# A change to a kernel

A Trainium2 kernel in raw Bass. Each change is traced through the code before it is run; then its result is given, and at the end why.

## The inputs

From the reference program:

~~~python
D_MODEL = 1024
BATCH = 1
SEQ = 256
DEPTH = 2
PLE_DIM = 256
HEAD_DIM = 64
DIFF_HEADS = 4
DIFF_QK = 2 * HEAD_DIM
DIFF_V = 2 * HEAD_DIM
FOX_HEADS = 4
FOX_DIM = HEAD_DIM
RET_HEADS = 4
RET_DIM = HEAD_DIM
WA = DIFF_HEADS * DIFF_V
WB = FOX_HEADS * FOX_DIM
WC = RET_HEADS * RET_DIM
MIX_WIDTH = WA + WB + WC
IN_SIZES = (DIFF_HEADS * DIFF_QK, DIFF_HEADS * DIFF_QK, WA, WB, WB, WB, FOX_HEADS, WC, WC, WC, WC)
IN_COLS = sum(IN_SIZES)
Q_BLOCK = 128
RET_CHUNK = 128
RET_THETA = 10000.0
D_FF_DENSE = 2816
N_EXPERTS = 8
TOP_K = 2
D_FF_EXPERT = 3584
N_DENSE = (DEPTH + 1) // 2
N_MOE = DEPTH // 2
EPS = 1e-6
NEG_INF = -1e30
MEM_LEN = 256
GROUP_WIDTH = D_MODEL // 2
D_MIX = 3 * GROUP_WIDTH
MOBA_HEAD_DIM = 64
MOBA_HEADS = GROUP_WIDTH // MOBA_HEAD_DIM
MOBA_BLOCK = 256
MOBA_TOPK = 3
MOBA_Q_CHUNK = 16
HGRN_HEAD_DIM = 128
HGRN_HEADS = GROUP_WIDTH // HGRN_HEAD_DIM
HGRN_CHUNK = 64
MEM_HEAD_DIM = 128
MEM_HEADS = GROUP_WIDTH // MEM_HEAD_DIM
ROPE_THETA = 500000.0
def setup_inputs(seed=0):
    out = dict(first_inputs(seed))
    for name, value in second_inputs(seed + 1).items():
        if name != "x":
            out[name + "_2"] = value
    return out
def setup_inputs(seed=0):
    import zlib
    import numpy as np
    out = dict(_drawn_inputs(seed))
    spreads = {}
    factors = {'ple_norm': 3.995,
     'norm_g_2': 4.072,
     'moba_q_norm_2': 8.0,
     'moba_k_norm_2': 8.0,
     'hgrn_lb_logits_2': 3.449,
     'hgrn_o_norm_2': 6.394,
     'mem_norm_g_2': 8.0,
     'mem_q_norm_2': 8.0,
     'mem_k_norm_2': 8.0}
    for name, (base, spread) in spreads.items():
        noise = np.random.default_rng([zlib.crc32(name.encode()), seed]).standard_normal(out[name].shape)
        drawn = base * np.exp(spread * noise) if base else spread * noise
        out[name] = __import__('jax').numpy.asarray(drawn.astype(out[name].dtype))
    for name, factor in factors.items():
        out[name] = (out[name] * factor).astype(out[name].dtype)
    return out
~~~

## The kernel

This version passes the check below. Parts that the changes do not touch are left out, as marked.

~~~python
import math
from contextlib import ExitStack
import numpy as np
import concourse.bass as bass
from concourse import mybir
F32 = mybir.dt.float32
F32R = mybir.dt.float32r
BF16 = mybir.dt.bfloat16
I32 = mybir.dt.int32
U8 = mybir.dt.uint8
ALU = mybir.AluOpType
ACT = mybir.ActivationFunctionType
AX_X = mybir.AxisListType.X
P = 128
SEQ = 256
NT = SEQ // P
D = 1024
KB = D // P
LAYERS = 2
EPS = 1e-6
# ... lines 21 to 27 left out
CHUNK = 512
GROUPS = FF_EXPERT // CHUNK
G = 512
# ... lines 31 to 34 left out
HALF = KB * CHUNK // 2
RAW = 7
TAIL = 5
EXTRA = (3, 2)
PARTS = 3
# ... lines 40 to 46 left out
def expert_order():
    order = []
# ... lines 49 to 78 left out
    before = (s < q).astype(np.float32)
# ... lines 80 to 85 left out
def program(nc, io, out, cut=99):
    ctx = ExitStack()
    with ctx:
        place, top = {}, [(nc.sbuf_base + 31) // 32 * 32]
        def sb(name, shape, dt=F32, over=None, skip=0):
            size = int(np.prod(shape[1:])) * {U8: 1, BF16: 2}.get(dt, 4)
            if over is None:
                place[name] = top[0]
                top[0] += (size + 31) // 32 * 32
            else:
                place[name] = place[over] + skip
            return nc.alloc_sbuf_tensor_at(name, shape, dt, offset=place[name])
        def sem(name):
            return ctx.enter_context(nc.semaphore(name))
        raw = sb("raw", [P, RAW, HALF])
        high = sb("high", [P, PARTS, HALF], F32R)
        low = sb("low", [P, PARTS, HALF], F32R)
        h = sb("h", [P, NT, D])
        yf = sb("yf", [P, NT * DMIX])
        xn = yf[:, 0:NT * D].rearrange("p (t d) -> p t d", t=NT)
# ... lines 106 to 108 left out
        xT_hi = sb("xT_hi", [P, KB, SEQ], F32R)
        xT_lo = sb("xT_lo", [P, KB, SEQ], F32R)
        mem_rows = sb("mem_rows", [P, NT, D], over="raw", skip=6 * 4 * HALF)
        km_rows = sb("km_rows", [P, NT * G], over="raw", skip=5 * 4 * HALF)
        g_final = sb("g_final", [P, D], over="raw", skip=5 * 4 * HALF + 4 * NT * G)
# ... lines 114 to 125 left out
        ident = sb("ident", [P, P])
# ... lines 127 to 138 left out
        inv_rope = sb("inv_rope", [P, ROPE_HALF])
        pos_i = sb("pos_i", [P, NT], I32)
# ... lines 141 to 147 stand in the diff
        rinv = sb("rinv", [P, 8 * NT])
        routing = sb("routing", [P, 10, NT, N_EXPERTS])
# ... lines 150 to 156 stand in the diff
        xg_lo = sb("xg_lo", [P, KB, P], F32R, over="qT", skip=4096)
        yT_hi = sb("yT_hi", [P, KB2 - KB, SEQ], F32R, over="qT")
        yT_lo = sb("yT_lo", [P, KB2 - KB, SEQ], F32R, over="qT", skip=4096)
# ... lines 160 to 181 left out
        landed = [sem(f"slot{i}_landed") for i in range(RAW)]
        high_done, low_done, pieces_used = sem("high_parts_done"), sem("low_parts_done"), sem("pieces_used")
        high_rows = sem("high_rows_taken")
        first_in = sem("first_in")
        consts_in, p_in, route_in, mem_in = sem("consts_in"), sem("p_in"), sem("route_in"), sem("mem_in")
        final_in, out_written = sem("final_in"), sem("out_written")
        unit_full, unit_act, unit_dve = sem("unit_full"), sem("unit_taken_act"), sem("unit_taken_dve")
# ... lines 189 to 195 stand in the diff
        ret_scores, ret_weights, ret_pv = sem("ret_scores"), sem("ret_weights"), sem("ret_pv")
        out_taken, y_ready = sem("out_banks_taken"), sem("y_ready")
        mem_squares, mem_ready = sem("mem_squares_summed"), sem("mem_rows_ready")
        gates_in = sem("hgrn_gates_in")
        hid_high, hid_ready = sem("hidden_high_ready"), sem("hidden_ready")
        z_used, gate_used = sem("z_used"), sem("gate_used")
        hg_qk, hg_scores, hg_pv = sem("hg_qk_ready"), sem("hg_scores"), sem("hg_pv")
        hg_placed = sem("hg_scores_placed")
        members_ready, rank_max, route_ready = sem("members_ready"), sem("rank_max_ready"), sem("route_ready")
        moe_names = ("sel", "tfull", "thigh", "tfree", "silu", "hm", "y", "step")
        moe_sems = [{n: sem(f"moe{p}_{n}") for n in moe_names} for p in range(2)]
        moe_sems[0].update(high=high_done, low=low_done, used=pieces_used, landed=landed, ring=(0, RAW))
        moe_sems[1].update(ring=EXTRA, high=sem("high_parts_done_overflow"), low=sem("low_parts_done_overflow"),
                           used=sem("pieces_used_overflow"),
                           landed=[sem(f"slot{i}_landed_overflow") for i in range(RAW)])
        stream, pieces_of, piece_size = [], {}, []
# ... lines 212 to 228 left out
        def unit(key, owner, piece=None, on=None):
# ... lines 230 to 244 left out
        def deep(w, c0, n):
            src = cols_of(w, c0, n)
# ... lines 247 to 351 left out
        att_first, att_n, out_use = {}, 0, {}
# ... lines 353 to 362 left out
        for l in range(LAYERS):
# ... lines 364 to 368 left out
            out_use["wo2", l] = len(out_use)
        last_piece = {("wo", l): pieces_of["wo", l][-1] for l in range(LAYERS)}
        last_piece.update({("wo2", l): pieces_of["wo2", l][-1] for l in range(LAYERS)})
        last_piece["ffn", 0] = pieces_of["dd", FB_DENSE // 2 - 1][0]
        h_at = {key: n + 1 for n, key in enumerate([("wo", 0), ("ffn", 0), ("ple", 0), ("wo", 1), ("ffn", 1),
# ... lines 374 to 379 stand in the diff
            k, n = piece_size[piece]
            return tuple(x[:, part_slot[piece], 0:k * n].rearrange("p (k n) -> p k n", k=k) for x in (high, low))
        def bank_of(key):
            return bank[unit_bank[key]]
        def filled(eng, key):
            eng.wait_ge(*unit_signal[key])
        def emptied(eng, key):
            owner, n = unit_at[key]
            eng.wait_ge(unit_act if owner == "act" else unit_dve, n)
# ... lines 389 to 393 left out
        def norm_input(eng, name):
            if name in norm_src:
                eng.wait_ge(h_ready, h_at[norm_src[name]])
            else:
                eng.wait_ge(first_in, FIRST)
            return h
# ... lines 400 to 403 left out
        def att_operands(name, u):
# ... lines 405 to 407 left out
            rows = slice(64 * (u % 2), 64 * (u % 2) + 64)
# ... lines 409 to 444 left out
        def _(sp):
            for dst, src in first_loads[-1:]:
                sp.dma_start(dst, src).then_inc(first_in, 16)
            def stream_expert(e, s, first, at0, slots):
                for k, (what, j, half) in enumerate(EXPERT_ORDER):
                    slot = at0 + k % slots
                    sp.wait_ge(s["low"], first + PER_EXPERT * e + k - slots + 1)
                    if what == "down":
                        r0 = j * CHUNK + half * 2 * P
                        src = io["moe_w_down"][0][bass.ds(e, 1), r0:r0 + 2 * P, :].rearrange(
                            "e (k p) n -> p (e k) n", p=P)
                        dst = raw[:, slot, :].rearrange("p (k n) -> p k n", k=2)
                    else:
                        w = io["moe_w_gate" if what == "gate" else "moe_w_up"][0]
                        r0 = half * (D // 2)
                        src = w[bass.ds(e, 1), r0:r0 + D // 2, j * CHUNK:(j + 1) * CHUNK].rearrange(
# ... lines 461 to 474 left out
            for n, (piece, key, src) in enumerate(stream):
                if key == "moe":
# ... lines 477 to 493 left out
                        sp.wait_ge(moe_sems[1]["low"], RAW + N_EXPERTS * PER_EXPERT)
                    sp.dma_start(mem_rows[:, :, :], io["mem_2"][0].rearrange("(t p) d -> p t d", p=P)).then_inc(mem_in, 16)
                    sp.dma_start(g_final[:, :], io["final_norm"].partition_broadcast(P)).then_inc(final_in, 16)
# ... lines 497 to 506 left out
            sp.wait_ge(h_ready, h_at["wo2", 1])
# ... lines 508 to 510 left out
        def _(pe):
            def norm(name):
                pe.wait_ge(xn_ready, norm_no[name] + 1)
                turn_rows(("norm", name), xn, range(4))
# ... lines 515 to 523 left out
            def exact(dst, stationary, moving, start, stop):
                pe.matmul(dst, stationary[0], moving[0], start=start, stop=False)
                pe.matmul(dst, stationary[0], moving[1], start=False, stop=False)
                return pe.matmul(dst, stationary[1], moving[0], start=False, stop=stop)
            def x_parts(k, cols):
# ... lines 529 to 548 stand in the diff
                        free_bank(pe, keys[t])
                    ready(piece)
# ... lines 551 to 563 stand in the diff
                q, k, _ = att_operands(name, u)
                for t, (c0, n) in enumerate(att_shape(name)[2]):
                    if name == "memory":
# ... lines 567 to 680 left out
            def ret_score(l, u):
                if u >= 2:
                    pe.wait_ge(ret_weights, HEADS4 * l + u - 1)
                rows, blk = slice(64 * (u % 2), 64 * (u % 2) + 64), 6 + u // 2
# ... lines 685 to 688 left out
            def ret_values(l, w):
                pe.wait_ge(ret_weights, HEADS4 * l + w + 1)
                src = ret_w[:, w, :]
# ... lines 692 to 697 left out
            def mixed(l):
# ... lines 699 to 703 left out
                pe.wait_ge(out_taken, out_use["ret", l] + 1)
# ... lines 705 to 709 left out
            def accumulate(key, l, c, block):
# ... lines 711 to 713 left out
                for k in range(2):
                    kk = 2 * block + k
                    rows = (xT_hi, xT_lo) if kk < KB else (yT_hi, yT_lo)
                    for t in range(NT):
                        for j in range(2):
                            last = exact(bank[4 + 2 * t + j][:, :], [x[:, kk % KB, tok(t)] for x in rows],
                                         [x[:, k, j * CHUNK:(j + 1) * CHUNK] for x in w],
# ... lines 721 to 727 stand in the diff
                    pe.wait_ge(hid_ready, j + 1)
                    piece = pieces_of["dd", j][0]
                    ready(piece)
                    w = parts(piece)
                    for f in range(2):
                        for t in range(NT):
                            for c in range(2):
                                at0 = f * SEQ + t * P
                                last = exact(bank[4 + 2 * t + c][:, :], [x[:, j % 2, at0:at0 + P] for x in (hT_hi, hT_lo)],
                                             [x[:, f, c * CHUNK:(c + 1) * CHUNK] for x in w],
# ... lines 738 to 755 stand in the diff
                last.then_inc(unit_full, 1)
                turn_p(1)
# ... lines 758 to 766 left out
                pe.transpose(bank_of(("rank_max",))[0:1, 0:P], lone[:, 0:1], ident[:, :]).then_inc(unit_full, 1)
            def expert(e, s, first, is_first, is_last):
# ... lines 769 to 771 left out
                def product(what, j):
                    for half in range(2):
                        k = EXPERT_ORDER.index((what, j, half))
                        pe.wait_ge(s["low"], first + PER_EXPERT * e + k + 1)
# ... lines 776 to 787 left out
                        else:
                            w = [x[:, k % PARTS, :].rearrange("p (k n) -> p k n", k=4) for x in (high, low)]
                            dst = bank[(0 if what == "gate" else 2) + j % 2]
                            for i in range(4):
                                kk = 4 * half + i
# ... lines 793 to 852 left out
            def experts():
                router()
                emptied(pe, ("rank_max",))
                pe.wait_ge(out_taken, out_use["wo", 1] + 1)
                all_experts(moe_sems[0], moe_first)
                pe.wait_ge(route_ready, 1)
                over = pe.value_load(flag_i[0:1, 0:1], min_val=0, max_val=1)
                with pe.If(over > 0):
                    pe.wait_ge(moe_sems[0]["tfree"], 14 * N_EXPERTS)
                    pe.nop().then_inc(moe_sems[1]["used"], RAW)
                    all_experts(moe_sems[1], RAW)
# ... lines 864 to 875 left out
            def layer_embedding(l):
# ... lines 877 to 880 left out
                for j in range(2):
                    for t in range(NT):
                        key = ("pproj", l, j, t)
                        free_bank(pe, key)
                        for k in range(2):
                            last = exact(bank_of(key)[:, :], (pT_hi[:, k, tok(t)], pT_lo[:, k, tok(t)]),
# ... lines 887 to 895 stand in the diff
                pe.wait_ge(out_taken, out_use["hgrn", l])
                n = (LEVELS + 2) * l
# ... lines 898 to 925 left out
                                             start=False, stop=True)
                last.then_inc(hg_pv, 1)
# ... lines 928 to 936 stand in the diff
                if l == 0:
                    dense()
# ... lines 939 to 941 left out
            for l in range(LAYERS):
                km, vm = ([(name, l, t) for t in range(NT)] for name in ("km", "vm"))
# ... lines 944 to 960 left out
                pe.wait_ge(out_taken, out_use["wo2", l])
# ... lines 962 to 975 left out
        def _(act):
            served, split_no, high_no = [0], [0], [0]
            def split(piece):
# ... lines 979 to 983 left out
                act.activation(high[:, slot, 0:k * n], raw[:, raw_slot[piece], 0:k * n], ACT.Copy).then_inc(high_done, 1)
            def splits(done):
                while split_no[0] <= done + PARTS and split_no[0] != moe_first and split_no[0] < len(raw_slot):
                    split(split_no[0])
                    split_no[0] += 1
            def high_rows_of(key, dst, scales=None):
                filled(act, key)
                for k in range(2):
                    last = act.activation(dst[k], bank_of(key)[:, k * SEQ:(k + 1) * SEQ], ACT.Copy,
                                          scale=1.0 if scales is None else scales[k])
                last.then_inc(high_rows, 1)
            def serve(dst, src, func, scale=1.0, bias=0.0):
                served[0] += 1
                act.wait_ge(dve_asks, served[0])
                act.activation(dst, src, func, scale=scale, bias=bias).then_inc(act_answers, 1)
# ... lines 999 to 1018 stand in the diff
                for t in range(NT):
                    last = act.activation(kT[:, 4 * t:4 * t + 4, :].rearrange("p a b -> p (a b)"), mem_rows[:, t, :], ACT.Square,
                                          accum_out=mem_sum[:, t:t + 1])
                last.then_inc(mem_squares, 1)
                serve_sqrt(NT)
# ... lines 1024 to 1028 left out
            def take(key, dst, scale=1.0, src=None, func=ACT.Copy):
                filled(act, key)
                act.activation(dst, bank_of(key)[:, :] if src is None else src, func, scale=scale).then_inc(unit_act, 1)
# ... lines 1032 to 1042 left out
            def copy_turned(name, g):
# ... lines 1044 to 1048 left out
                act.activation(probsT[:, g % 2, 0:n], bank[2 + g % 2][:, 0:n], ACT.Copy).then_inc(att_copied, 1)
# ... lines 1050 to 1103 left out
            def gathered(s, full, banks):
                for a in range(2):
                    act.wait_ge(s["tfull"], full + a)
                    for k in range(4):
                        i = 4 * a + k
                        last = act.activation(xg_hi[:, i, :], bank[banks[a]][:, k * P:(k + 1) * P], ACT.Copy,
                                              scale=gcols[:, norm_gain["ffn", 1], i:i + 1])
                    last.then_inc(s["thigh"], 1)
            def expert(e, s, first, loads0, is_last):
                def copy(j):
                    x = hidden_at(j, is_last)
                    act.wait_ge(s["tfull"], 14 * e + x - 1)
                    act.activation(hT_hi[:, j % 2, :], bank[6 + x % 2][:, :], ACT.Copy).then_inc(s["thigh"], 1)
# ... lines 1117 to 1141 left out
                    expert(e, s, first, loads0, False)
                expert(N_EXPERTS - 1, s, first, loads0, True)
# ... lines 1144 to 1150 stand in the diff
                for i in range(2):
                    take(("qa", l, i), flat(qT, 2 * i, 2), 0.125)
                splits(pieces_of["ka", l][1])
                if l == 0:
                    serve(lbs[:, 1, 1, :], lbs[:, 1, 0, :], ACT.Sigmoid)
# ... lines 1156 to 1163 left out
                serve_sqrt(8)
                emptied(act, ("vgc", l, 1))
                act.activation(sg[:, :, :], sg[:, :, :], ACT.Silu).then_inc(gates_in, 1)
                splits(pieces_of["wo", l][0])
# ... lines 1168 to 1175 stand in the diff
                        filled(act, ("dg", j))
                        if j >= 2:
                            emptied(act, ("du", j - 2))
                        act.activation(gated[:, j % 2, :], bank_of(("dg", j))[:, :], ACT.Silu).then_inc(unit_act, 1)
# ... lines 1180 to 1183 left out
                        act.activation(hT_hi[:, j % 2, :], hm[:, j % 2, :], ACT.Copy).then_inc(hid_high, 1)
                        if j == 2:
# ... lines 1186 to 1192 stand in the diff
                    act.wait_ge(route_ready, 1)
                    all_experts(moe_sems[0], moe_first, moe_landed)
# ... lines 1195 to 1210 stand in the diff
                    mem_sums()
                for j in range(2):
                    splits(pieces_of["pg", l, j][0])
                    for t in range(NT):
                        n = (l * 2 + j) * NT + t
# ... lines 1216 to 1222 stand in the diff
            for l in range(LAYERS):
                if l == 0:
                    splits(pieces_of["km", l][0])
                norm_sums(("mix2", l))
# ... lines 1227 to 1230 left out
                act.wait_ge(gate_used, 4 * LAYERS)
# ... lines 1232 to 1271 left out
                for j in (0, 1, 4, 5):
                    rows = xT_hi if j < 4 else yT_hi
                    high_rows_of(("yT2", l, j), [rows[:, (2 * j + k) % KB, :] for k in range(2)])
                splits(pieces_of["z", l, 1][1])
                serve_sqrt(8)
                splits(pieces_of["wo2", l][1])
                for j in (2, 3):
# ... lines 1279 to 1285 stand in the diff
            def split(piece):
                k, n = piece_size[piece]
                slot, src = part_slot[piece], raw[:, raw_slot[piece], 0:k * n]
# ... lines 1289 to 1291 left out
            def splits(done):
                while split_no[0] <= done + PARTS and split_no[0] != moe_first and split_no[0] < len(raw_slot):
                    split(split_no[0])
                    split_no[0] += 1
            def low_rows_of(key, low_dst, high_src, scales=None):
                high_no[0] += 1
                dve.wait_ge(high_rows, high_no[0])
                for k in range(2):
                    src = bank_of(key)[:, k * SEQ:(k + 1) * SEQ]
# ... lines 1301 to 1307 left out
            def mark():
                mark_no[0] += 1
                return dve.tensor_copy(marks[:, mark_no[0]:mark_no[0] + 1], ident[:, 0:1])
            def link(ins):
                steps[0] += 1
                ins.then_inc(dve_step, 1)
                dve.wait_ge(dve_step, steps[0])
            def ask(ins):
                asked[0] += 1
                ins.then_inc(dve_asks, 1)
                dve.wait_ge(act_answers, asked[0])
            def rstd_ask(sums, n, scale):
                asked[0] += 1
                dve.tensor_scalar(stat[:, 0, 0:n], sums, scale, EPS, ALU.mult, ALU.add).then_inc(dve_asks, 1)
            def rstd_answer(n):
                dve.wait_ge(act_answers, asked[0])
                link(dve.reciprocal(stat[:, 1, 0:n], stat[:, 1, 0:n]))
            def rstd(sums, n, scale):
                rstd_ask(sums, n, scale)
                rstd_answer(n)
# ... lines 1328 to 1341 stand in the diff
                    last = dve.tensor_scalar(xn[:, t, :], src[:, t, :], stat[:, 1, t:t + 1], None, ALU.mult)
                last.then_inc(xn_ready, 1)
            def norm_low(name):
                gain = gcols[:, norm_gain[name], :]
                for j in range(4):
# ... lines 1347 to 1354 stand in the diff
                rstd(mem_sum[:, :], NT, 1.0 / D)
                for t in range(NT):
                    last = dve.tensor_scalar(mem_rows[:, t, :], mem_rows[:, t, :], stat[:, 1, t:t + 1], None, ALU.mult)
# ... lines 1358 to 1369 left out
            def take(key, dst, src=None):
                filled(dve, key)
                dve.tensor_copy(dst, bank_of(key)[:, :] if src is None else src).then_inc(unit_dve, 1)
            def flat(tensor, c0, n):
                return tensor[:, c0:c0 + n, :].rearrange("p a b -> p (a b)")
            def add_acc(key, l):
                dve.wait_ge(pieces_used, last_piece[key, l] + 1)
# ... lines 1377 to 1385 stand in the diff
                for t, (c0, n) in enumerate(att_shape(name)[2]):
                    i = u * NT + t
                    last = dve.tensor_reduce(negmax[:, i:i + 1], bank[g % 2][:, c0:c0 + n], AX_X, ALU.max, negate=True)
                last.then_inc(att_max, 1)
            def attention1(l):
# ... lines 1391 to 1393 left out
                for i in range(len(RUN1)):
                    if i == 4:
                        for t in range(NT):
# ... lines 1397 to 1399 left out
                            dve.tensor_copy(v[:, t, 512:768], bank_of(key)[:, 0:256]).then_inc(unit_dve, 1)
                    if i == 6:
                        key = ("forgetT", l)
                        filled(dve, key)
                        dve.tensor_scalar(fox[:, 0, :], bank_of(key)[0:HEADS4, 0:SEQ], bforget[:, l:l + 1], None,
                                          ALU.add).then_inc(unit_dve, 1)
# ... lines 1406 to 1512 left out
            def head_norm(buf, heads, gain):
                n = G // heads
                rows = buf[:, :].rearrange("p (t h n) -> p t h n", t=NT, h=heads)
# ... lines 1516 to 1562 left out
            def mixer(l):
# ... lines 1564 to 1578 left out
                dve.tensor_copy(yc.rearrange("p t h n -> p h t n"),
                                bank[5][:, :].rearrange("p (h t n) -> p h t n", h=4, t=NT)).then_inc(out_taken, 1)
                turned_y(0)
                turned_y(1)
                dve.wait_ge(out_taken, out_use["ret", l] + 1)
# ... lines 1584 to 1594 left out
                splits(pieces_of["wo", l][0])
                turned_y(2)
                splits(pieces_of["wo", l][1])
# ... lines 1598 to 1604 stand in the diff
                    emptied(dve, ("dg", j))
                    filled(dve, ("du", j))
                    if j >= 2:
                        dve.wait_ge(hid_ready, j - 1)
                    dve.tensor_tensor(hm[:, j % 2, :], gated[:, j % 2, :], bank_of(("du", j))[:, :],
                                      ALU.mult).then_inc(unit_dve, 1)
# ... lines 1611 to 1614 left out
                    if j == 2:
                        low_rows_of(("pT", 0), [pT_lo[:, k, :] for k in range(2)], [pT_hi[:, k, :] for k in range(2)])
                    if j >= 1:
# ... lines 1618 to 1624 stand in the diff
                    return routing[:, n, :, :]
                def wide(x):
                    return x.to_broadcast([P, NT, N_EXPERTS])
                take(("logits",), r(LG), bank_of(("logits",))[:, 0:16].rearrange("p (t n) -> p t n", t=NT))
# ... lines 1629 to 1642 left out
                dve.tensor_tensor(r(MEM), r(GT), r(EQ), ALU.add).then_inc(members_ready, 1)
# ... lines 1644 to 1652 left out
                dve.tensor_scalar(r(RANK), bank_of(key)[:, 0:16].rearrange("p (t n) -> p t n", t=NT), 1.0, None,
                                  ALU.add).then_inc(unit_dve, 1)
# ... lines 1655 to 1688 left out
            def scattered(s, e, x):
                for n in range(4):
                    t, c = n // 2, n % 2
                    cols = slice(c * CHUNK, (c + 1) * CHUNK)
# ... lines 1693 to 1700 left out
            def expert(e, s, first, first_slot, is_first, is_last):
# ... lines 1702 to 1707 left out
                for q, (what, j, half) in enumerate(EXPERT_ORDER):
# ... lines 1709 to 1712 left out
                    if (what, half) == ("gate", 1):
                        if j == 0:
# ... lines 1715 to 1717 left out
                            dve.tensor_copy(pickGT[:, 0, :], bank[6][:, 0:SEQ]).then_inc(s["tfree"], 1)
# ... lines 1719 to 1733 left out
            def all_experts(s, first, first_slot):
# ... lines 1735 to 1737 left out
                gathered(s, 0, (6, 7))
                expert(0, s, first, first_slot, True, False)
# ... lines 1740 to 1746 stand in the diff
                dve.wait_ge(route_ready, 1)
# ... lines 1748 to 1754 stand in the diff
                dve.wait_ge(moe_sems[0]["tfree"], 14 * N_EXPERTS)
                mark().then_inc(h_ready, 1)
            def layer_embedding(l):
                norm_rows(("ple", l))
# ... lines 1759 to 1762 left out
                for j in range(2):
                    splits(pieces_of["pg", l, j][0])
                    for t in range(NT):
                        n = (l * 2 + j) * NT + t
                        cols = slice(j * CHUNK, (j + 1) * CHUNK)
                        emptied(dve, ("gate", l, j, t))
                        product = scr[:, (n % 2) * CHUNK:(n % 2 + 1) * CHUNK]
                        if n >= 2:
# ... lines 1771 to 1777 stand in the diff
                mark().then_inc(h_ready, 1)
            def hgrn(l):
                tot = a1[:, :].rearrange("p (h s) -> p h s", h=HEADS4)
                dve.wait_ge(gates_in, LAYERS + l + 1)
                dve.wait_ge(out_taken, out_use["hgrn", l])
# ... lines 1783 to 1791 left out
                mark().then_inc(hg_qk, 1)
# ... lines 1793 to 1799 left out
                def gate_rows(i):
                    c = Z_ORDER[i]
                    cols = slice(c * G, (c + 1) * G)
# ... lines 1803 to 1806 left out
                for lv in range(LEVELS + 1):
# ... lines 1808 to 1826 left out
                    if lv == 5:
# ... lines 1828 to 1830 left out
                        mark().then_inc(y_ready, 1)
# ... lines 1832 to 1841 left out
                last.then_inc(out_taken, 1)
                dve.wait_ge(out_taken, out_use["hgrn", l] + 1)
# ... lines 1844 to 1850 left out
                mark().then_inc(y_ready, 1)
# ... lines 1852 to 1855 left out
                splits(last_piece["wo2", l] - 1)
                add_acc("wo2", l)
# ... lines 1858 to 1866 stand in the diff
                    experts()
                layer_embedding(l)
            norm_rows("final")
            def moba_rows(n, l, buf):
                link(head_norm(buf, 8, g_moba[:, n, l, :]))
                rows = buf[:, :].rearrange("p (t h n) -> p t h n", t=NT, h=8)
# ... lines 1873 to 1879 stand in the diff
                splits(pieces_of["km", l][1])
                norm_low(("mix2", l))
                emptied(dve, ("km", l, 1))
# ... lines 1883 to 1898 left out
def kernel(**inputs):
# ... lines 1900 to 1913 left out
    io = {name: nc.dram_tensor(f"in_{name}", a.shape, _mybir.dt.from_np(a.dtype), kind="ExternalInput").ap()
# ... lines 1915 to 1919 left out
~~~

## The check

Each version is built for the chip and then run in the instruction-level simulator with its race detector on. The run must end, and the outputs must be finite and agree with the reference within bounds. A version can fail by a data race, a semaphore race, a deadlock, NaN or inf, wrong values, a read of memory that it has not written, or a refusal by the build. The simulator fills memory that was never written with NaN and refuses most reads of bytes that still belong to an earlier tile. The race detector takes semaphore waits and drains, with what follows from them, as order. Queue order serves between TensorE's matmuls and transposes, except in the row-tile case below; on another engine it does not order a compute instruction's write after an earlier compute instruction's read, whatever the distance. It also counts as data races, when nothing orders them, two engines on one PSUM bank and 32-partition quadrant, reads included; two matmuls from different row tiles of one tiling mode into one bank and quadrant; and two Pool instructions in which different Q7 cores both read or both write the same 16 partitions, the cores being counted from each operand's start partition. A wait on an engine's compute instruction covers its earlier compute instructions. Most reads of SBUF or PSUM bytes last written under another tensor's name are refused, padding included.

## Change 1, to the kernel above

~~~diff
--- before.py
+++ after.py
@@ -141,7 +141,7 @@
         lbs = sb("lbs", [P, 2, LAYERS, HEADS4])
         lam = sb("lam", [P, LAYERS])
         stat = sb("stat", [P, 2, 16])
-        ssum = sb("ssum", [P, NT])
+        ssum = sb("ssum", [P, 2, NT])
         mem_sum = sb("mem_sum", [P, NT])
         rowsum = sb("rowsum", [P, 8 * NT])
         negmax = sb("negmax", [P, 8 * NT])
@@ -150,7 +150,7 @@
         forget_rows = sb("forget_rows", [P, NT, HEADS4])
         rtw = sb("rtw", [P, KB, N_EXPERTS])
         lone = sb("lone", [P, 8])
-        marks = sb("marks", [P, 32])
+        marks = sb("marks", [P, 64])
         flag_i = sb("flag_i", [1, 1], I32)
         bank = [ctx.enter_context(nc.psum_tensor(f"bank{i}", [P, 512], F32)) for i in range(8)]
         xg_hi = sb("xg_hi", [P, KB, P], F32R, over="qT")
@@ -189,7 +189,7 @@
         act_step, dve_step = sem("act_step"), sem("dve_step")
         dve_asks, act_answers = sem("dve_asks"), sem("act_answers")
         setup_dve, squares = sem("setup_dve"), sem("squares_summed")
-        xn_ready, h_ready = sem("xn_ready"), sem("h_ready")
+        xn_ready, h_ready, h_part = sem("xn_ready"), sem("h_ready"), sem("h_part_summed")
         att_scores, att_max, att_exp = sem("att_scores"), sem("att_max"), sem("att_exp")
         att_turned, att_copied, att_pv = sem("att_turned"), sem("att_copied"), sem("att_pv")
         cum_ready, rotated, normed = sem("cum_ready"), sem("rotated"), sem("heads_normed")
@@ -374,6 +374,9 @@
                                                     ("ple", 1), "final", ("wo2", 0), ("wo2", 1)])}
         norm_src = {("ffn", 0): ("wo", 0), ("ple", 0): ("ffn", 0), ("mix", 1): ("ple", 0), ("ffn", 1): ("wo", 1),
                     ("ple", 1): ("ffn", 1), "final": ("ple", 1), ("mix2", 0): "final", ("mix2", 1): ("wo2", 0)}
+        part_first = {key: 4 * n for n, key in enumerate([("wo", 0), ("ffn", 0), ("wo", 1), "final"])}
+        part_first["wo2", 0] = part_first["final"] + NT
+        part_first["wo2", 1] = part_first["wo2", 0] + 4
         norm_gain = {("mix", 0): 0, ("mix", 1): 1, ("ffn", 0): 2, ("ffn", 1): 3, ("ple", 0): 4, ("ple", 1): 5,
                      ("mix2", 0): 6, ("mix2", 1): 7, ("mem", 0): 8, ("mem", 1): 9}
         def parts(piece):
@@ -529,20 +532,22 @@
                 return xT_hi[:, k, cols], xT_lo[:, k, cols]
             def ready(piece):
                 pe.wait_ge(low_done, piece + 1)
-            def feature(key, piece):
+            def feature(key, piece, name=None):
                 free_bank(pe, key)
                 ready(piece)
                 w = parts(piece)
-                for b in range(2):
-                    for k in range(KB):
-                        last = exact(bank_of(key)[:, b * SEQ:(b + 1) * SEQ],
-                                     [x[:, k, b * P:(b + 1) * P] for x in w], x_parts(k, slice(0, SEQ)),
-                                     k == 0, k == KB - 1)
+                if name is None:
+                    order = [(b, k) for b in range(2) for k in range(KB)]
+                else:
+                    order = [(b, k) for k in range(KB) for b in range(2)]
+                for b, k in order:
+                    if name is not None and b == 0 and k % 2 == 0:
+                        emptied(pe, ("norm", name, k // 2))
+                    last = exact(bank_of(key)[:, b * SEQ:(b + 1) * SEQ],
+                                 [x[:, k, b * P:(b + 1) * P] for x in w], x_parts(k, slice(0, SEQ)),
+                                 k == 0 and (name is None or b == 0), k == KB - 1 and (name is None or b == 1))
                 last.then_inc(pieces_used, 1)
-            def features(keys, wkey):
-                for key, piece in zip(keys, pieces_of[wkey]):
-                    feature(key, piece)
-            def rows_half(keys, wkey, half, tiles=range(NT), rows=(xT_hi, xT_lo)):
+            def rows_half(keys, wkey, half, tiles=range(NT), rows=(xT_hi, xT_lo), name=None):
                 piece = pieces_of[wkey][half]
                 for t in tiles:
                     if half == 0:
@@ -551,13 +556,15 @@
                     w = parts(piece)
                     for k in range(KB // 2):
                         kk = half * (KB // 2) + k
+                        if name is not None and t == 0 and kk % 2 == 0:
+                            emptied(pe, ("norm", name, kk // 2))
                         last = exact(bank_of(keys[t])[:, 0:piece_size[piece][1]], [x[:, kk, tok(t)] for x in rows],
                                      [x[:, k, :] for x in w], kk == 0, kk == KB - 1)
                 if tiles[-1] == NT - 1:
                     last.then_inc(pieces_used, 1)
-            def rows_units(keys, wkey, rows=(xT_hi, xT_lo)):
+            def rows_units(keys, wkey, rows=(xT_hi, xT_lo), name=None):
                 for half in range(2):
-                    rows_half(keys, wkey, half, rows=rows)
+                    rows_half(keys, wkey, half, rows=rows, name=name)
             def scores(name, u, g):
                 if g >= 2:
                     pe.wait_ge(att_exp, g - 1)
@@ -721,7 +728,6 @@
                                          (c, k) == (0, 0), (c, k) == (len(pieces) - 1, 1))
                 last.then_inc(pieces_used, 1)
             def dense():
-                emptied(pe, ("norm", ("ffn", 0), 3))
                 pe.wait_ge(out_taken, out_use["ffn", 0])
                 pairs = FB_DENSE // 2
                 def down(j):
@@ -738,18 +744,19 @@
                                              j == 0 and f == 0, j == pairs - 1 and f == 1)
                     last.then_inc(pieces_used, 1)
                 for j in range(pairs):
-                    features([("dg", j)], ("dg", j))
-                    features([("du", j)], ("du", j))
+                    feature(("dg", j), pieces_of["dg", j][0], ("ffn", 0) if j == 0 else None)
+                    feature(("du", j), pieces_of["du", j][0])
                     if j == 2:
                         turn_p(0)
                     if j >= 1:
                         down(j - 1)
                 down(pairs - 1)
             def router():
-                emptied(pe, ("norm", ("ffn", 1), 3))
                 free_bank(pe, ("logits",))
                 for t in range(NT):
                     for k in range(KB):
+                        if t == 0 and k % 2 == 0:
+                            emptied(pe, ("norm", ("ffn", 1), k // 2))
                         for n, x in enumerate(x_parts(k, tok(t))):
                             last = pe.matmul(bank_of(("logits",))[:, t * 8:t * 8 + 8], x.bitcast(F32), rtw[:, k, :],
                                              start=(k == 0 and n == 0), stop=(k == KB - 1 and n == 1))
@@ -887,9 +894,8 @@
                                          [x[:, k, j * CHUNK:(j + 1) * CHUNK] for x in w], k == 0, k == 1)
                         last.then_inc(unit_full if (j, t) != (1, 1) else pieces_used, 1)
                 norm(("ple", l))
-                emptied(pe, ("norm", ("ple", l), 3))
                 for j in range(2):
-                    rows_units([("gate", l, j, t) for t in range(NT)], ("pg", l, j))
+                    rows_units([("gate", l, j, t) for t in range(NT)], ("pg", l, j), name=("ple", l) if j == 0 else None)
                     if (l, j) == (1, 0):
                         turn_mem(0)
             def hgrn(l):
@@ -928,9 +934,10 @@
             pe.wait_ge(first_in, FIRST)
             for l in range(LAYERS):
                 norm(("mix", l))
-                emptied(pe, ("norm", ("mix", l), 3))
-                for name in ("qa", "ka"):
-                    features([(name, l, i) for i in range(2)], (name, l))
+                for i in range(2):
+                    feature(("qa", l, i), pieces_of["qa", l][i], ("mix", l) if i == 0 else None)
+                for i in range(2):
+                    feature(("ka", l, i), pieces_of["ka", l][i])
                 attention1(l)
                 mixed(l)
                 norm(("ffn", l))
@@ -999,20 +1006,33 @@
             def serve_sqrt(n):
                 serve(stat[:, 1, 0:n], stat[:, 0, 0:n], ACT.Sqrt)
             def norm_sums(name):
-                src = norm_input(act, name)
+                src = norm_src.get(name)
+                if src is None or src == ("ffn", 1):
+                    norm_input(act, name)
                 if norm_no[name]:
                     act.wait_ge(xn_ready, norm_no[name])
-                for t in range(NT):
-                    last = act.activation(xn[:, t, :], src[:, t, :], ACT.Square, accum_out=ssum[:, t:t + 1])
+                by_half = src in (("ple", 0), ("ple", 1))
+                for n in range(2 * NT):
+                    t, j = (n % 2, n // 2) if by_half else (n // 2, n % 2)
+                    if by_half:
+                        act.wait_ge(gate_used, 4 * src[1] + n + 1)
+                    elif src == "final":
+                        act.wait_ge(h_part, part_first[src] + t + 1)
+                    elif src in part_first:
+                        act.wait_ge(h_part, part_first[src] + n + 1)
+                    cols = slice(j * CHUNK, (j + 1) * CHUNK)
+                    last = act.activation(xn[:, t, cols], h[:, t, cols], ACT.Square, accum_out=ssum[:, j, t:t + 1])
                 last.then_inc(squares, 1)
-                serve_sqrt(NT)
+                serve(stat[:, 1, 0:NT], stat[:, 0, 0:NT], ACT.Sqrt, scale=1.0 / D)
             def norm_high(name):
                 gain = gcols[:, norm_gain[name], :]
                 for j in range(4):
                     high_rows_of(("norm", name, j), [xT_hi[:, 2 * j + k, :] for k in range(2)],
                                  [gain[:, 2 * j + k:2 * j + k + 1] for k in range(2)])
-            def norm(name):
+            def norm(name, ahead=None):
                 norm_sums(name)
+                if ahead is not None:
+                    splits(ahead)
                 norm_high(name)
             def mem_sums():
                 act.wait_ge(mem_in, 16)
@@ -1144,7 +1164,7 @@
             for dst, src in first_loads[:-1]:
                 act.dma_start(dst, src).then_inc(first_in, 16)
             for l in range(LAYERS):
-                norm(("mix", l))
+                norm(("mix", l), pieces_of["pg", 0, 1][1] if l else None)
                 if l == 0:
                     splits(-1)
                 splits(pieces_of["qa", l][0])
@@ -1168,8 +1188,7 @@
                 turned_y(2)
                 splits(pieces_of["wo", l][1])
                 turned_y(3)
-                splits(last_piece["wo", l])
-                norm(("ffn", l))
+                norm(("ffn", l), last_piece["wo", l])
                 if l == 0:
                     for j in range(FB_DENSE // 2):
                         splits(pieces_of["dg", j][0])
@@ -1186,7 +1205,6 @@
                             high_rows_of(("pT", 0), [pT_hi[:, k, :] for k in range(2)])
                         if j >= 1:
                             splits(pieces_of["dd", j - 1][0])
-                    splits(last_piece["ffn", 0])
                 else:
                     high_rows_of(("pT", 1), [pT_hi[:, k, :] for k in range(2)])
                     serve(routing[:, 5, :, :], routing[:, 5, :, :], ACT.Exp)
@@ -1195,16 +1213,16 @@
                     over = act.value_load(flag_i[0:1, 0:1], min_val=0, max_val=1)
                     with act.If(over > 0):
                         act.wait_ge(pieces_used, moe_first + N_EXPERTS * PER_EXPERT)
-                        act.activation(marks[:, 31:32], ident[:, 0:1], ACT.Copy).then_inc(moe_sems[1]["high"], RAW)
+                        act.activation(marks[:, 63:64], ident[:, 0:1], ACT.Copy).then_inc(moe_sems[1]["high"], RAW)
                         all_experts(moe_sems[1], RAW, [0] * RAW)
                         act.wait_ge(moe_sems[1]["used"], RAW + N_EXPERTS * PER_EXPERT)
                     act.wait_ge(pieces_used, moe_first + N_EXPERTS * PER_EXPERT)
                     split_no[0] = moe_first + N_EXPERTS * PER_EXPERT
                     splits(moe_first + N_EXPERTS * PER_EXPERT - 1)
+                norm_sums(("ple", l))
                 for j in range(2):
                     for t in range(NT):
                         take(("pproj", l, j, t), projected(j, t))
-                norm_sums(("ple", l))
                 splits(pieces_of["pp", l][0])
                 norm_high(("ple", l))
                 if l == 1:
@@ -1216,7 +1234,8 @@
                         if n >= 2:
                             act.wait_ge(gate_used, n - 1)
                         take(("gate", l, j, t), gatebuf[:, n % 2, :], func=ACT.Sigmoid)
-                    splits(pieces_of["pg", l, j][1])
+                    if j == 0:
+                        splits(pieces_of["pg", l, j][1])
                     if (l, j) == (1, 0):
                         mem_high(0)
             norm_sums("final")
@@ -1279,7 +1298,7 @@
                     high_rows_of(("yT2", l, j), [xT_hi[:, 2 * j + k, :] for k in range(2)])
                 if l == 0:
                     mem_high(1)
-                splits(last_piece["wo2", l])
+                splits(last_piece["wo2", l] - 1)
         @block.vector
         def _(dve):
             steps, asked, split_no, high_no = [0], [0], [0], [0]
@@ -1328,14 +1347,16 @@
             def norm_rows(name):
                 src = norm_input(dve, name)
                 dve.wait_ge(squares, norm_no[name] + 1)
-                rstd(ssum[:, :], NT, 1.0 / D)
+                ask(dve.scalar_tensor_tensor(out=stat[:, 0, 0:NT], in0=ssum[:, 0, :], scalar=D * EPS, in1=ssum[:, 1, :],
+                                             op0=ALU.add, op1=ALU.add))
+                link(dve.reciprocal(stat[:, 1, 0:NT], stat[:, 1, 0:NT]))
                 if name == "final":
                     dve.wait_ge(final_in, 16)
                     for t in range(NT):
                         link(dve.tensor_scalar(h[:, t, :], h[:, t, :], stat[:, 1, t:t + 1], None, ALU.mult))
-                        last = dve.tensor_tensor(h[:, t, :], h[:, t, :], g_final[:, :], ALU.mult)
-                    last.then_inc(h_ready, 1)
-                    dve.wait_ge(h_ready, h_at["final"])
+                        dve.tensor_tensor(h[:, t, :], h[:, t, :], g_final[:, :], ALU.mult).then_inc(h_part, 1)
+                    dve.wait_ge(h_part, part_first["final"] + NT)
+                    mark().then_inc(h_ready, 1)
                     mark().then_inc(xn_ready, 1)
                     return
                 for t in range(NT):
@@ -1347,8 +1368,10 @@
                     ks = range(2 * j, 2 * j + 2)
                     low_rows_of(("norm", name, j), [xT_lo[:, k, :] for k in ks], [xT_hi[:, k, :] for k in ks],
                                 [gain[:, k:k + 1] for k in ks])
-            def norm(name):
+            def norm(name, ahead=None):
                 norm_rows(name)
+                if ahead is not None:
+                    splits(ahead)
                 norm_low(name)
             def mem_norm():
                 dve.wait_ge(mem_squares, 1)
@@ -1377,9 +1400,10 @@
                 for t in range(NT):
                     for j in range(2):
                         cols = slice(j * CHUNK, (j + 1) * CHUNK)
-                        last = dve.tensor_tensor(h[:, t, cols], h[:, t, cols], bank[4 + 2 * t + j][:, :], ALU.add)
-                last.then_inc(out_taken, 1)
-                dve.wait_ge(out_taken, out_use[key, l] + 1)
+                        dve.tensor_tensor(h[:, t, cols], h[:, t, cols], bank[4 + 2 * t + j][:, :],
+                                          ALU.add).then_inc(h_part, 1)
+                dve.wait_ge(h_part, part_first[key, l] + 4)
+                mark().then_inc(out_taken, 1)
                 mark().then_inc(h_ready, 1)
             def maxima(name, u, g):
                 dve.wait_ge(att_scores, g + 1)
@@ -1598,7 +1622,6 @@
                 turned_y(3)
                 splits(last_piece["wo", l] - 1)
                 add_acc("wo", l)
-                splits(last_piece["wo", l])
             def dense():
                 for j in range(FB_DENSE // 2):
                     splits(pieces_of["dg", j][0])
@@ -1618,7 +1641,6 @@
                         splits(pieces_of["dd", j - 1][0])
                 splits(last_piece["ffn", 0] - 1)
                 add_acc("ffn", 0)
-                splits(last_piece["ffn", 0])
             LG, TOP, GT, EQ, MEM, EX, RANK, CE, CMB, TMP = range(10)
             def routes():
                 def r(n):
@@ -1740,7 +1762,7 @@
                 with dve.Fori(1, N_EXPERTS - 1) as e:
                     expert(e, s, first, first_slot, False, False)
                 expert(N_EXPERTS - 1, s, first, first_slot, False, True)
-            pick_place, pick_gate = ssum[:, :], rinv[:, 8:8 + NT]
+            pick_place, pick_gate = ssum[:, 0, :], rinv[:, 8:8 + NT]
             def experts():
                 routes()
                 all_experts(moe_sems[0], moe_first, 0)
@@ -1748,7 +1770,7 @@
                 over = dve.value_load(flag_i[0:1, 0:1], min_val=0, max_val=1)
                 with dve.If(over > 0):
                     for i in range(RAW):
-                        dve.tensor_copy(marks[:, 24 + i:25 + i], ident[:, 0:1]).then_inc(moe_sems[1]["low"], 1)
+                        dve.tensor_copy(marks[:, 48 + i:49 + i], ident[:, 0:1]).then_inc(moe_sems[1]["low"], 1)
                     all_experts(moe_sems[1], RAW, P)
                 split_no[0] = moe_first + N_EXPERTS * PER_EXPERT
                 splits(moe_first + N_EXPERTS * PER_EXPERT - 1)
@@ -1771,7 +1793,8 @@
                             dve.wait_ge(gate_used, n - 1)
                         link(dve.tensor_tensor(product, gatebuf[:, n % 2, :], projected(j, t), ALU.mult))
                         dve.tensor_tensor(h[:, t, cols], h[:, t, cols], product, ALU.add).then_inc(gate_used, 1)
-                    splits(pieces_of["pg", l, j][1])
+                    if j == 0:
+                        splits(pieces_of["pg", l, j][1])
                     if (l, j) == (1, 0):
                         mem_low(0)
                 dve.wait_ge(gate_used, 4 * (l + 1))
@@ -1858,9 +1881,9 @@
             dve.wait_ge(first_in, FIRST)
             link(dve.memset(lone[:, :], 0.0))
             for l in range(LAYERS):
-                norm(("mix", l))
+                norm(("mix", l), pieces_of["pg", 0, 1][1] if l else None)
                 mixer(l)
-                norm(("ffn", l))
+                norm(("ffn", l), last_piece["wo", l])
                 if l == 0:
                     dense()
                 else:
@@ -1873,7 +1896,8 @@
                 rotate(rows, 8, 0, ROPE_HALF, rope, rows,
                        [scr[:, 0:512], scr[:, 512:1024], probs[:, 0, :]]).then_inc(normed, 1)
             for l in range(LAYERS):
-                splits(pieces_of["km", l][0] - l)
+                if l == 0:
+                    splits(pieces_of["km", l][0])
                 norm_rows(("mix2", l))
                 for i in range(NT):
                     take(("km", l, i), km_rows[:, i * G:(i + 1) * G])
~~~

### Trace

1. The diff, hunk by hunk.
- `ssum` becomes [P, 2, NT]; `marks` goes from 32 to 64 columns; new semaphore `h_part`; new table `part_first`.
- `feature` gains `name`: k-outer order, four waits on norm units, new start/stop flags. `features` goes.
- `rows_half`/`rows_units` gain `name`. `dense`, `router`, the embedding and the layer loop lose `emptied(pe, ("norm", .., 3))`.
- ACT `norm_sums`: four half-row squares behind `h_part` or `gate_used`, and Sqrt with scale 1/D. `norm` gains `ahead`.
- Splits move or go after wo, ffn, pg (j=1) and wo2. `norm_sums(("ple", l))` moves ahead of the pproj takes.
- DVE: `norm_rows` uses `scalar_tensor_tensor`; final and `add_acc` increment `h_part` and then mark.
- `pick_place` becomes `ssum[:, 0, :]`; overflow marks move to 48+i and 63.

2. Does `feature` with interleaved halves lose a sum? Both halves b share one bank, columns 0:256 and 256:512. (b,k)=(0,0) has start true. The Trainium skill's PSUM page says that this clears the bits of the whole 2 KiB bank. Then (1,0) runs `k == 0 and (name is None or b == 0)` = false: its bits are clear, so its first matmul overwrites and its next two add. (0,1) finds set bits and adds. Had (1,0) started, the k=0 sum of b=0 would be lost; it does not. The last pair (1,7) carries stop and `pieces_used`. With name None, the old order and flags remain.

3. Are the xT rows there when read? At b=0, k=0,2,4,6 PE waits for norm units 0,1,2,3. Unit j covers blocks 2j and 2j+1 in `norm_low`, so k=0,1 need unit 0 and k=6,7 need unit 3. The low write follows `dve.wait_ge(high_rows, high_no[0])`, so ACT's high write is covered too. In `rows_half`, kk=0,2 wait in half 0 and kk=4,6 in half 1, both at t=0; t=1 comes later on the same queue. The router waits alike. Later features come after unit 3 has been waited for. For target banks, `free_bank(pe, key)` still precedes the matmuls; its body is left out.

4. `part_first` against the real increments. `add_acc` wo 0: 1..4; ffn 0: 5..8; wo 1: 9..12; final: 13, 14; wo2 0: 15..18; wo2 1: 19..22. The table gives 0, 4, 8, 12, 14, 18. ("ffn",1) makes no `h_part` increment and has no entry. ACT for ("ffn",0), n=0: t=0, j=0, waits 1; n=3: t=1, j=1, waits 4; the DVE loop has the same t-outer order. For ("mix2",0), src "final" waits 13 for t=0 and 14 for t=1. For ("ple",1), src ("ffn",1) takes `norm_input`. ("mix",0) has src None and waits FIRST. DVE alone increments `h_part`, so no other increment can meet a wait.

5. By half: ("mix",1) waits `gate_used` 1..4 and "final" 5..8, with t=n%2 and j=n//2. DVE counts n=(l*2+j)*NT+t, with t innermost, so the regions match. Does ACT's early write of `xn` hit a reader? The ple transposes read `xn`, and ACT waited for all four of those units in `high_rows_of`. DVE's earlier `xn` writes are behind `xn_ready`. Could `projected` share `xn`? The passing order took pproj first and then squared into `xn`, with the products reading `projected` afterwards, so they are disjoint. `gatebuf` and `scr` placement is left out; nothing printed puts them in `yf`.

6. Early `xn` writes after an accumulation: `yf` also holds mixer rows that PE reads. The first `h_part` increment stands behind `dve.wait_ge(pieces_used, last_piece[key, l] + 1)`, so PE and earlier DVE work is covered transitively. DVE meanwhile writes other halves of `h`. DVE's next in-place change of `h` waits for `squares`.

7. Arithmetic: stat0 = (ssum0 + D*EPS) + ssum1, ACT gives sqrt(stat0/D) = sqrt(mean + EPS), then the reciprocal. The inputs are two SBUF tensors on the same partitions: same quadrant, legal. `ask` waits for the answer and `link` orders the reciprocal. ACT rewrites `ssum` only after `serve` has waited on that DVE read. `pick_place` writes sit between norm ffn 1 and the `h_ready` wait of ple 1.

8. `add_acc` waits for `h_part` = first+4 before marking `out_taken`, so PE cannot refill banks 4..7 early. Final: the second multiply is ordered by `link` behind the first; h_part 14 is waited for before `h_ready`. Columns of `marks`: five `add_acc` calls and one final add six marks to a count that fitted below 24, so they stay below 48; 48..54 and 63 are apart. `marks` grows 128 bytes; `ssum` stays in its 32-byte slot. The total cannot be formed.

9. Could the moved splits deadlock? `splits(d)` reaches piece d+3 and needs piece d used. After wo: DVE's `splits(last-1)` reaches last+2, so dg 0 is ready. ACT does sums, serve, splits; DVE does rows with its ask, then splits: the ask comes before any block, and piece `last` was used before `add_acc`. After ffn 0: ACT's `splits(dd 9)` and DVE's `splits(last-1)` both reach last+2, so pp is split before PE wants it. ACT's `norm_sums(("ple", 0))` needs only DVE, and PE at pproj merely waits for the takes.

10. pg 0 1: `splits(pg[0])` covers pg[1]; PE finishes all gates, and then both engines split ahead inside norm mix 1, before the high/low rows that PE awaits. pg 1 1: pg[0]+3 reaches both km pieces if km follows in the stream. `final_in` is issued directly after `mem_in`, which `mem_sums` already needed, so final does not depend on the removed split.

11. wo2 0 to km 1: last-1+3 reaches last+2, both km pieces. DVE then does `norm_rows`, takes km and calls `splits(km[1])`. PE completes km without a vm piece, since pieces are used in stream order. PE's lines 944-960 and ACT's 1227-1230 are left out. After wo2 1 no piece remains.

12. Serve order around ple: ACT's serve for ple is still the next one after its ffn serves, and the pproj takes contain no serve, so the counts match DVE's asks.

13. Weighing: no fault is found. The riskiest access is ACT's half-row read of `h` with its write into `xn` during the gate phase, closed by `act.wait_ge(gate_used, 4 * src[1] + n + 1)`. What remains is unseen aliasing and unseen split order. The forecast is a pass.

Verdict before the run: it passes the check (chance of passing: 85 in 100).

### Result

The version deadlocked.

~~~text
DeadlockException: Deadlock detected!
simulate(): machine quiescent with 22 timeline(s) still parked — deadlock:
  core 0 I-11516: parked on SemWait { wait: SyncWait { sync_type: semaphore, id: 129, ant_name: Some("h_part_summed"), wait_mode: sem_ge_imm, wait_value: Some(1), wait_reg: None }, receive_overhead_ns: 8 }
  core 0 I-14326: parked on SemWait { wait: SyncWait { sync_type: semaphore, id: 107, ant_name: Some("high_parts_done"), wait_mode: sem_ge_imm, wait_value: Some(20), wait_reg: None }, receive_overhead_ns: 7 }
[cut]
~~~

## Trying a fix

The message, cut after two of 22 parked timelines, shows one wait for `h_part_summed` at 1 and one for `high_parts_done` at 20. The first is ACT in `norm_sums(("ffn", 0))`; the second is likely DVE in `splits`, wanting piece 19. Four two-block `wo` pieces cover the 1024 rows. ACT's last call before the norm, `splits(pieces_of["wo", l][1])`, reaches index 1+3, so `last+1`. DVE's `splits(last_piece["wo", l] - 1)` reaches `last+2` and stands before `add_acc`, the sole source of that `h_part` increment. Each waits for the other: the change moved ACT's `splits(last_piece["wo", l])` behind the sums. ACT must reach `last+2` before `norm_sums`, as DVE does; the rest can stay behind. After ffn 0 and wo2 ACT already reaches `last+2`, so those places need nothing.

~~~diff
--- before.py
+++ after.py
@@ -1189,4 +1189,5 @@
                 splits(pieces_of["wo", l][1])
                 turned_y(3)
+                splits(last_piece["wo", l] - 1)
                 norm(("ffn", l), last_piece["wo", l])
                 if l == 0:
~~~

ACT now splits the high parts through `last+2` once PE has used piece `last-1`, whose low part DVE's earlier splits supply. DVE then gets its 20th high part, reaches `add_acc` and increments `h_part`. Split order and counts stay equal on both engines, and no space is added. Remaining risk: a second mismatch in unprinted split calls, or a race of the early squares with rows in `yf`, hidden so far by the deadlock. Chance of passing: 83 in 100.

The patched version passed the check.

The patched version passed: the cycle is gone and nothing it hid failed the check, though it was not run on a chip. The patch cures the fault. The sums keep their waits on `h_part`; the splits through `last+2` now stand before them, and only piece `last+3` stays behind them. DVE's wait for the high part lies in the left-out lines of its `split`; the parked wait for 20 and the patch that passed bear it out. ACT's reach after ffn 0 rests partly on the left-out stream order. No hunk was tested alone.

## Why change 1 failed

An engine may wait for another engine's increment only if that engine can reach the increment without something the waiter supplies later. This follows from the code: `add_acc("wo", l)` stands behind DVE's own split call, and a low part needs ACT's high part first. Before the change, ACT's `splits(last_piece["wo", l])` stood before the norm and made every high part that DVE's call asked for. The Trainium skill's hang page lists unsatisfiable semaphore waits as a cause of hangs, so a chip would hang too (not run).

The trace in hindsight. Step 9 went wrong. It says "ACT does sums, serve, splits; DVE does rows with its ask, then splits: the ask comes before any block". It traced DVE's waits only from `norm_rows` onwards. It did use the reach of the DVE split that stands before `add_acc`, last+2, but never asked how far ACT had split by then.

The count it lacked follows from `for k in range(2)` in `accumulate` and MIX_WIDTH = 1024: four pieces, so wo[1]+3 is one short.

For ffn 0 the same step compared both engines, and the reaches agree if dd 9 is last-1, as PE's order of use suggests. The comparison was not made for wo. Step 4 confirmed the `h_part` numbers, which are right, but did not ask what DVE needs from ACT before the first increment. Step 13's "no fault is found" falls with step 9. The patched version adds the one missing call, and the rest of the change passed with it.

To carry over. When a split call moves behind a new wait on another engine, compare how many pieces each engine has split at that point. The engine that must raise the awaited semaphore must not first need a part that the waiting engine has yet to make.
